# A change to a kernel

A Trainium2 kernel in Tile. Each change is traced through the code before it is run; then its result is given, and at the end why.

## The inputs

From the reference program:

~~~python
D_MODEL = 1024
BATCH = 1
SEQ = 256
DEPTH = 2
N_META = 16
N_A_LAYERS = DEPTH // 2
N_B_LAYERS = DEPTH - N_A_LAYERS
CONV_W = 3
N_HEADS = 8
QK_NOPE_DIM = 128
QK_ROPE_DIM = 64
V_DIM = 128
Q_RANK = 384
KV_RANK = 256
ROPE_THETA = 10000.0
Q_BLOCK = 128
N_GROUPS = 8
EXPERTS_PER_GROUP = 8
N_EXPERTS = N_GROUPS * EXPERTS_PER_GROUP
TOP_K_IN_GROUP = 2
D_EXPERT = 256
EXPERT_BLOCK = 128
NORM_EPS = 1e-6
MIX_WIDTH = 2 * D_MODEL
HEAD_DIM = 128
HGRN_WIDTH = MIX_WIDTH // 2
NSA_WIDTH = MIX_WIDTH - HGRN_WIDTH
HGRN_HEADS = HGRN_WIDTH // HEAD_DIM
NSA_HEADS = NSA_WIDTH // HEAD_DIM
NSA_KV_GROUPS = 2
NSA_HEADS_PER_GROUP = NSA_HEADS // NSA_KV_GROUPS
KV_WIDTH = NSA_KV_GROUPS * HEAD_DIM
N_BRANCHES = 3
HGRN_CHUNK = 64
CMP_BLOCK = 32
CMP_STRIDE = 16
SEL_BLOCK = 64
N_SELECT = 16
WINDOW = 512
ROPE_THETA_2 = 500000.0
ROT_DIM = HEAD_DIM // 4
FORCE_SCORE = 1e4
IN_COLS = sum(IN_SPLITS)
_drawn_inputs = setup_inputs
def setup_inputs(seed=0):
    out = dict(first_inputs(seed))
    for name, value in second_inputs(seed + 1).items():
        if name != "x":
            out[name + "_2"] = value
    return out
def setup_inputs(seed=0):
    import zlib
    import numpy as np
    out = dict(_drawn_inputs(seed))
    spreads = {}
    factors = {'kv_norm_g': 6.676,
     'ckv_norm_g': 6.503,
     'cq_norm_g': 8.0,
     'cmp_pos_k_2': 8.0,
     'cmp_b1_k_2': 64.0,
     'cmp_b1_v_2': 8.0}
    for name, (base, spread) in spreads.items():
        noise = np.random.default_rng([zlib.crc32(name.encode()), seed]).standard_normal(out[name].shape)
        drawn = base * np.exp(spread * noise) if base else spread * noise
        out[name] = __import__('jax').numpy.asarray(drawn.astype(out[name].dtype))
    for name, factor in factors.items():
        out[name] = (out[name] * factor).astype(out[name].dtype)
    return out
~~~

## The kernel

This version passes the check below. Parts that the changes do not touch are left out, as marked.

~~~python
from contextlib import ExitStack, contextmanager
from itertools import chain
import numpy as np
import concourse.bass as bass
import concourse.tile as tile
from concourse import mybir
from concourse.bass import ds
F32 = mybir.dt.float32
BF16 = mybir.dt.bfloat16
F32R = mybir.dt.float32r
I32 = mybir.dt.int32
U32 = mybir.dt.uint32
AF = mybir.ActivationFunctionType
ALU = mybir.AluOpType
AX = mybir.AxisListType
PSUM = bass.MemoryType.PSUM
D = 1024
KT = 8
S = 256
META = 16
T = META + S
TILES = ((0, 16), (16, 128), (144, 128))
NE = 64
FE = 256
CAP = 32
BIG = 512
MAXOV = 16
EPS = 1e-6
NEG = -1e30
WSLOT = KT * T
WBUFS = 20
LEVELS = (64, 32, 16, 8, 4, 2)
SPLITS = (("hq", 1024), ("hf", 1024), ("hi", 1024), ("hz", 1024), ("nq", 1024), ("kc", 256), ("vc", 256),
          ("ks", 256), ("vs", 256), ("kw", 256), ("vw", 256), ("ng", 24), ("nz", 1024))
OFF = {}
# ... lines 36 to 39 left out
def const_arrays():
# ... lines 41 to 48 left out
    c1["iota1"] = np.tile(np.arange(1, CAP + 1)[None], (128, 1))
    c1["emask"] = (p[:, None] // CAP == np.arange(4)[None])
    c1["pcol1"] = p[:, None] + np.ones((1, 1))
    c1["iota64"] = np.tile(np.arange(64)[None], (128, 1))
    c1["thr"] = np.tile(CAP * np.arange(1, 9)[None], (128, 1))
    ev, cv = np.meshgrid(np.arange(64), np.arange(1, 9), indexing="ij")
    c1["ovbase"] = np.tile((ev * BIG + cv * CAP).reshape(1, -1), (128, 1))
# ... lines 56 to 74 left out
    c2["cval"] = np.stack([(p >= 31), np.ones(128)], 1)
    half = 16
    inv = f(500000.0) ** (f(-2.0) * np.arange(half, dtype=f) / f(32))
    for nm, pos in (("b", np.arange(S)), ("c", np.minimum(16 * n + 31, S - 1))):
        ang = (pos.astype(f)[:, None] * inv[None, :]).astype(f)
# ... lines 80 to 100 left out
class Builder:
    def __init__(self, tc, a, out, lays, stop=None, dbg=None):
        self.tc, self.nc, self.a, self.out = tc, tc.nc, a, out
        self.lays = lays
        self.stop, self.dbg = stop, dbg
        self.ev = 0
    def wload(self, src, kt, cols):
        w = self.wp.tile([128, WSLOT], F32, name="w", tag="w")
        v = w[:, :kt * cols].rearrange("p (k c) -> p k c", k=kt)
        self.nc.sync.dma_start(out=v, in_=src.rearrange("(k p) c -> p k c", p=128))
        return v
    def wload_flat(self, src):
        w = self.wp.tile([128, WSLOT], F32, name="w", tag="w")[:, :KT * 256]
        self.nc.sync.dma_start(out=w, in_=src)
        return w
    def wload_four(self, src):
        w = self.wp.tile([128, WSLOT], F32, name="w", tag="w")[:, :KT * 256]
        self.nc.sync.dma_start(out=w.rearrange("p (e k m) -> p e k m", e=4, k=2), in_=src)
        return w
    def half(self, name, dt=F32):
        if name in self.halves:
            return self.halves.pop(name)
        w = self.wp.tile([128, WSLOT], dt, name=name, tag="w")
        self.halves[name] = w[:, 1024:2048]
        return w[:, :1024]
    def slot(self, name, n=T, dt=F32):
        w = self.wp.tile([128, WSLOT], dt, name=name, tag="w")
        return w[:, :KT * n].rearrange("p (k t) -> p k t", k=KT)
    def ahead(self, n):
        while self.plan_i < len(self.plan) and len(self.ready) < n:
            self.ready.append(self.plan[self.plan_i]())
            self.plan_i += 1
    def take(self):
        self.ahead(1)
        w = self.ready.pop(0)
        self.taken += 1
        self.ahead(self.depth)
        return w
    def make_plan(self):
        a, P = self.a, []
        kinds = self.kinds = {}
        def dense(src, c0, n, kind=self.split_w, g=None):
            k = src.shape[0] // 128
            P.append(lambda: self.wload(src[:, c0:c0 + n], k, n))
            kinds[len(P) - 1] = lambda w: kind(w, self.vec[g] if g else None)
        def moe(layer, following):
            for q in range(NE // 4):
                if q == NE // 4 - EARLY:
# ... lines 149 to 166 left out
        def first_mla():
            dense(a["w_dkv"], 0, 256, g="kv")
            dense(a["w_dq"][0], 0, 256, g="mix1")
        moe(0, first_mla)
        dense(a["w_dq"][0], 256, 128, g="mix1")
        dense(a["w_dkv"], 256, 64, self.split_rope, "kv")
        for src, i, n in (("ukv", 0, 1024), ("uq", 0, 384), ("uq", 1, 384), ("uq", 2, 384), ("ukv", 1, 1024), ("uq", 3, 384)):
            if src == "ukv":
                dense(a["w_ukv"], n * i, n, g="ckv")
            else:
                dense(a["w_uq"][0], n * i, n, self.split_heads, "cq0")
        for half in range(2):
            for g in range(2):
                dense(a["w_o"][0, 512 * half:512 * half + 512], 512 * g, 512)
        moe(1, lambda: [dense(a["w_in_2"][0], OFF["hq"] + c, 256) for c in (0, 256)])
        for l in range(2):
            for nm, c0, n in ORDER2[l == 0:]:
# ... lines 184 to 187 left out
                else:
                    for c in range(c0, c0 + n, 256):
                        dense(a["w_in_2"][l], OFF[nm] + c, 256)
            for half in range(2):
                for g in range(4):
                    s = a["w_out_2"][l, 1024 * half:1024 * half + 1024]
                    dense(s, 256 * g, 256)
        self.plan, self.plan_i, self.ready, self.halves = P, 0, [], {}
        self.taken, self.parts = 0, []
        self.depth = DEPTH['conv']
        self.nscr = (1, 6)
    def copy(self, out, in_, eng=None, scale=1.0):
        if eng is None:
            self.ev += 1
            eng = "av"[self.ev % 2]
        if eng == "a":
            f = AF.Copy if isinstance(scale, float) else AF.Identity
            self.nc.scalar.activation(out=out, in_=in_, func=f, scale=scale)
        elif isinstance(scale, float):
            self.nc.vector.tensor_copy(out, in_)
        else:
            self.nc.vector.tensor_scalar(out, in_, scale, None, op0=ALU.mult)
    def mm(self, out, lhsT, rhs, start, stop):
        self.nc.tensor.matmul(out, lhsT, rhs, start=start, stop=stop)
    def bank(self, tag="mm"):
        return self.pp.tile([128, 512], F32, name=tag, tag=tag, bufs=self.banks.get(tag))
    def banked(self, name, **tags):
        self.banks = tags
        return self.tc.tile_pool(name=name, bufs=1, space=PSUM)
    def split(self, x, hi, lo, g=None):
        nc = self.nc
        if g is None:
            nc.scalar.activation(out=hi, in_=x, func=AF.Copy)
            self.sub(lo, x, hi)
            return hi, lo
        for k in range(x.shape[1]):
            col, h = g[:, k:k + 1], hi[:, k].bitcast(F32)
            nc.scalar.activation(out=hi[:, k], in_=x[:, k], func=AF.Identity, scale=col)
            nc.vector.scalar_tensor_tensor(lo[:, k], x[:, k], col, h, op0=ALU.mult, op1=ALU.subtract)
        return hi, lo
    def sub(self, lo, x, hi):
        V, h = self.nc.vector, hi.bitcast(F32)
        if len(x.shape) == 3 and x.shape[1] * x.shape[2] >= 1024:
            m = (x.shape[1] + 1) // 2
            for k in (slice(0, m), slice(m, x.shape[1])):
                V.tensor_tensor(out=lo[:, k], in0=x[:, k], in1=h[:, k], op=ALU.subtract)
        else:
            V.tensor_tensor(out=lo, in0=x, in1=h, op=ALU.subtract)
    def presplit(self, n):
        while len(self.parts) < n and self.taken in self.kinds:
            f = self.kinds[self.taken]
            self.parts.append(f(self.take()))
    def take_split(self):
        self.presplit(2)
        return self.parts.pop(0)
    def split_w(self, w, g):
        K, n = w.shape[1], w.shape[2]
        return self.split(w, *[t[:, :K * n].rearrange("p (k c) -> p k c", k=K) for t in self.pair()], g)
    def pair(self):
        return [self.wp.tile([128, WSLOT], F32R, name="w" + x, tag="w") for x in "hl"]
    def split_heads(self, w, g):
        pair = [t[:, :3 * 384].rearrange("p (k c) -> p k c", k=3) for t in self.pair()]
        src = w.rearrange("p k (h c) -> p k h c", c=192)
        for lo, hi, o in ((0, 128, slice(0, 256)), (128, 192, slice(256, 384))):
            self.split(src[:, :, :, lo:hi], *[t[:, :, o].rearrange("p k (h c) -> p k h c", h=2) for t in pair], g)
        return pair
    def split_rope(self, w, g):
        pair = [self.half("wk", F32R).rearrange("p (k j c) -> p k j c", k=KT, j=2) for _ in range(2)]
        for k in range(KT):
            self.copy(w[:, k], w[:, k], "a", g[:, k:k + 1])
        for j in range(2):
            self.split(w, *[t[:, :, j] for t in pair])
        return [t.rearrange("p k j c -> p k (j c)") for t in pair]
    def dense(self, out, w, x, ws, xs=slice(None), start=True, stop=True):
        K = w[0].shape[1]
        for k in range(K):
            for a, (l, r) in enumerate(((w[0], x[0]), (w[0], x[1]), (w[1], x[0]))):
                self.mm(out, l[:, k, ws], r[:, k, xs], start and k == a == 0, stop and k == K - 1 and a == 2)
    def split_x(self, name, src, n, g=None, new=None):
        l, h = self.slot(name, n, F32R), self.slot(name + "h", n, F32R)
        for k in range(KT):
            x = src[:, k]
            if g is not None:
                x = new("nx", [128, n])
                self.nc.vector.tensor_scalar(x, src[:, k], g[:, k:k + 1], None, op0=ALU.mult)
            self.split(x, h[:, k], l[:, k])
        return h, l
    def sumsq(self, new, src, n, g=None):
        nc = self.nc
        acc, last = new("acc", [128, n]), []
        for k in range(KT):
            sq = acc if k == 0 else new("sq", [128, n])
            nc.scalar.activation(out=sq, in_=src[:, k], func=AF.Square, scale=1.0 if g is None else g[:, k:k + 1])
            if k >= KT - 2:
                last.append(sq)
            elif k:
                nc.vector.tensor_add(acc, acc, sq)
        return [acc] + last
    def total(self, terms, n, tag="mm"):
        ps = self.bank(tag)
        for i, t in enumerate(terms):
            self.mm(ps[:, :n], self.ones, t, i == 0, i == len(terms) - 1)
        return ps[:, :n]
    def column(self, row, tiles, pool, name):
        c = pool.tile([128, len(tiles)], F32, name=name, tag=name)
        p = self.bank()
        for i, (t0, n) in enumerate(tiles):
            self.mm(p[:n, i:i + 1], row[:, t0:t0 + n], self.ident[:, 0:1], True, True)
        for i, (t0, n) in enumerate(tiles):
            self.nc.vector.tensor_copy(c[:n, i:i + 1], p[:n, i:i + 1])
        return c
    def scratch(self, pool):
        def maker(tag, bufs):
            return lambda name, shape: pool.tile(shape, F32, name=name, tag=tag, bufs=bufs)
        return maker("big", self.nscr[0]), maker("small", self.nscr[1])
    def rsqrt(self, new, ss, dim, r=None):
        nc, V = self.nc, self.nc.vector
        sh = list(ss.shape)
        ms = new("ms", sh)
        V.tensor_scalar(ms, ss, 1.0 / dim, EPS, op0=ALU.mult, op1=ALU.add)
        r = new("rstd", sh) if r is None else r
        nc.scalar.activation(out=r, in_=ss, func=AF.Ln, scale=1.0 / dim, bias=self.eps[:sh[0]])
        nc.scalar.activation(out=r, in_=r, func=AF.Exp, scale=-0.5)
        V.tensor_mul(ms, ms, r)
        V.scalar_tensor_tensor(ms, ms, -0.5, r, op0=ALU.mult, op1=ALU.mult)
        V.scalar_tensor_tensor(r, ms, 1.5, r, op0=ALU.add, op1=ALU.mult)
        return r
    @contextmanager
    def in_order(self, *engines, after=False):
        traced = self.nc.cur_bb.bb.instructions
        n = len(traced)
        yield
        for e in engines:
            last = [i for i in traced[:n] if i.engine == e.engine][-1:] if after else []
            mine = last + [i for i in traced[n:] if i.engine == e.engine]
            for a, b in zip(mine, mine[1:]):
                self.tc.add_manual_dep(b, a.name, mybir.DependencyInfo(
                    mybir.DependencyClass.NoSync, mybir.DependencyReason.DATA), reason="in_order")
    def exp_ln(self):
        self.tc.keep_in_program_order(self.nc.scalar.preload_act_table_set("natural_log_exp_and_others"))
    def mark(self, label):
        if MARKS is not None:
            MARKS.append((int(self.nc.get_next_instruction_name().split("-")[1]), label))
    def dump(self, name, ap):
        if self.dbg and name in self.dbg:
            self.nc.sync.dma_start(out=self.dbg[name], in_=ap)
    def build(self):
        nc, tc, a = self.nc, self.tc, self.a
        with ExitStack() as st:
# ... lines 337 to 339 left out
            self.wp = st.enter_context(tc.tile_pool(name="wp", bufs=WBUFS))
            with ExitStack() as s1:
                self.start(st, s1)
                self.conv()
                self.dump("h1", self.hT)
                if self.stop == "conv":
                    return
                self.moe(0)
                self.dump("h2", self.hT)
                if self.stop == "moe0":
                    return
                self.mla()
                self.dump("h3", self.hT)
                if self.stop == "mla":
                    return
                self.moe(1)
                self.dump("h4", self.hT)
                if self.stop == "moe1":
                    return
            self.block2()
    def load_consts(self, pool, i):
        c = pool.tile([128, self.a[f"const{i}"].shape[1]], F32, name=f"const{i}")
        self.nc.sync.dma_start(out=c, in_=self.a[f"const{i}"])
        self.c.update({k: c[:, o:o + n] for k, (o, n) in self.lays[i].items()})
    def start(self, st, s1):
        nc, tc, a = self.nc, self.tc, self.a
        self.kp = kp = st.enter_context(tc.tile_pool(name="kp", bufs=1))
        self.cp = cp = s1.enter_context(tc.tile_pool(name="c1", bufs=1))
        self.c, self.vec = {}, {}
        self.mark("load")
        self.exp_ln()
        self.hT = self.slot("hT")
        with self.banked("ldp", mm=4) as self.pp:
            xs = []
            for i, (t0, n) in enumerate(TILES):
                x = self.half("x")
                nc.sync.dma_start(out=x[:n], in_=a["meta_tokens"] if i == 0 else a["x"][0, t0 - META:t0 - META + n])
                xs.append(x[:n])
# ... lines 378 to 380 left out
            self.eps = kp.tile([128, 1], F32, name="eps")
            nc.vector.memset(self.eps, EPS)
            self.three = kp.tile([128, 1], F32, name="three")
            nc.vector.memset(self.three, 1.5)
            self.load_vectors(0, (
                ("mix", a["norm_mix_g"]), ("ffn", a["norm_ffn_g"]), ("conv", a["conv_w"][0, :, 0, :]),
                ("kv", a["kv_norm_g"]), ("fin", a["final_norm_g"]), ("ckv", a["ckv_norm_g"]), ("cq", a["cq_norm_g"])))
            self.ahead(self.depth)
# ... lines 389 to 393 left out
    def load_vectors(self, i, table):
        nc = self.nc
        raw = self.cp.tile([128, 128], F32, name="raw", tag="raw")
        cols = self.kp.tile([128, 128], F32, name=f"vec{i}")
        o = 0
        for name, v in table:
            L = v.shape[0] if len(v.shape) == 2 else 1
# ... lines 401 to 409 left out
    def start_more(self):
# ... lines 411 to 415 left out
        for l in range(2):
            self.gpk.append(cp.tile([128, KT], F32, name=f"gpk{l}"))
            nc.sync.dma_start(out=self.gpk[l], in_=a["norm_ffn_g"][l].rearrange("(p k) -> p k", k=KT))
        self.gg = self.kp.tile([128, KT], F32, name="gg")
# ... lines 420 to 422 left out
        self.ones16 = cp.tile([128, 128], BF16, name="ones16")
        nc.gpsimd.tensor_copy(self.ones16, self.ones)
        self.before16 = cp.tile([128, 128], BF16, name="before16")
        nc.gpsimd.tensor_copy(self.before16, self.c["before"])
    def only2(self, hT):
        nc, tc = self.nc, self.tc
        with ExitStack() as st:
            self.make_plan()
            self.wp = st.enter_context(tc.tile_pool(name="wp", bufs=WBUFS))
# ... lines 432 to 440 left out
    def add_h(self, k, ps, t0=0):
        self.nc.vector.tensor_add(self.hT[:, k, t0:], self.hT[:, k, t0:], ps)
    def conv(self):
        nc, tc, a = self.nc, self.tc, self.a
        V = nc.vector
        self.mark("conv")
        with tc.tile_pool(name="cv", bufs=1) as cp, self.banked("cvp", mm=5, lg=1, tp=2) as self.pp:
            new = self.scratch(cp)[1]
            hn = self.split_x("hn", self.hT, T, self.vec["mix0"], new)
            self.presplit(2)
            cw = [self.vec[f"conv{s}"] for s in range(3)]
            r, r2 = [cp.tile([128, T], F32, name=nm) for nm in ("r", "r2")]
            yh, yl = self.slot("yh", T, F32R), self.slot("yl", T, F32R)
            for g in range(4):
                if g == 1:
                    self.start_more()
                cs = cp.tile([128, 2, T], F32, name="cs", bufs=2)
                z = cp.tile([128, 2, T + 2], F32, name="z", bufs=2)
# ... lines 459 to 490 left out
    def router(self, layer, new, lgt, tpt):
        nc, V, a = self.nc, self.nc.vector, self.a
        self.layer = layer
        self.tiles = TILES[layer:]
# ... lines 495 to 497 left out
        rt = self.cp.tile([128, KT, 72], F32, name="rt", tag="rt")
        nc.scalar.dma_start(out=rt[:, :, 0:8], in_=a["w_grp"][layer].rearrange("(k p) e -> p k e", p=128))
        nc.scalar.dma_start(out=rt[:, :, 8:72], in_=a["w_exp"][layer].rearrange("(k p) e -> p k e", p=128))
        with self.in_order(V, after=True):
            V.tensor_tensor(out=rt, in0=rt, in1=g[:, :, None].to_broadcast([128, KT, 72]), op=ALU.mult)
        self.hp = [[self.half("hp0" if n < 128 else "hp", F32R).rearrange("t (k p) -> t k p", k=KT) for _ in "hl"]
                   for _, n in self.tiles]
        if b0 == 0:
# ... lines 506 to 525 left out
        lgs = self.cp.tile([72, T], F32, name="lgs", tag="lgs")[:, :nT]
        self.copy(lgs, lg[:72, :nT], "a")
        pl = self.bank(tpt)
        self.L = self.cp.tile([128, 3, 72], F32, name="L", tag="L")
# ... lines 530 to 534 left out
        self.ssum = self.cp.tile([128, 3], F32, name="ssum", tag="ssum")
# ... lines 536 to 544 left out
    def by_tile(self, out, p, n):
        nt, first = len(self.tiles), int(self.b0 == 0)
        if first:
            self.nc.vector.tensor_copy(out[:META, 0], p[:META, 0:n])
        self.nc.vector.tensor_copy(out[:, first:nt], p[:, n * first:n * nt].rearrange("p (i c) -> p i c", c=n))
    def token_major(self, quarter, tag="mm"):
        nc, rest = self.nc, []
        for i, (t0, n) in enumerate(self.tiles):
            p = self.bank(tag)
            for q in range(2):
                nc.tensor.transpose(p[:n, 128 * q:128 * q + 128], self.hT[:, 2 * quarter + q, t0:t0 + n], self.ident)
            hi, lo = [t[:n, :, 32 * quarter:32 * quarter + 32].rearrange("t k p -> t p k") for t in self.hp[i]]
            x = p[:n, :256].rearrange("t (p k) -> t p k", k=8)
            nc.scalar.activation(out=hi, in_=x, func=AF.Copy)
            rest.append(lambda lo=lo, x=x, hi=hi: nc.vector.tensor_tensor(out=lo, in0=x, in1=hi.bitcast(F32), op=ALU.subtract))
        return rest
    def route(self, mp, rp):
        nc, c = self.nc, self.c
        V = nc.vector
        def tl(name, shape, dt=F32):
            p = mp if name in ("cm", "code", "counts", "wt", "g5") else rp
            return p.tile(shape, dt, name=name, tag=name)
        with self.in_order(nc.tensor):
            with self.in_order(V):
                chosen = self.choose(mp, tl)
        return chosen[-1], lambda: self.weigh(tl, *chosen[:-1])
    def keep_busy(self, n):
        p = self.bank("idle")
        for i in range(n):
            self.nc.tensor.transpose(p[:, 128 * (i % 4):128 * (i % 4) + 128], self.ident, self.ident)
    def choose(self, mp, tl):
        nc, c = self.nc, self.c
        V = nc.vector
        tiles, b0, nt, nT = self.tiles, self.b0, len(self.tiles), self.nT
        first = int(tiles[0][1] < 128)
        L = self.L[:, :nt]
# ... lines 581 to 589 left out
        V.tensor_copy(gf, gi[:, :, 0:1])
        oh = tl("oh", [128, nt, 8])
        i64 = c["iota64"]
        V.tensor_tensor(out=oh, in0=i64[:, None, 0:8].to_broadcast([128, nt, 8]),
                        in1=gf.to_broadcast([128, nt, 8]), op=ALU.is_equal)
        tmp = tl("tmp8", [128, nt, 8, 8])
        V.tensor_tensor(out=tmp, in0=L[:, :, 8:72].rearrange("p i (g e) -> p i e g", g=8),
                        in1=oh[:, :, None, :].to_broadcast([128, nt, 8, 8]), op=ALU.mult)
        ein = tl("ein", [128, nt, 8])
        V.tensor_reduce(out=ein, in_=tmp, axis=AX.X, op=ALU.add)
# ... lines 600 to 627 left out
    def weigh(self, tl, oh2, asg, cm, L, gm, em):
        nc, c = self.nc, self.c
        V = nc.vector
        tiles, nt, i64 = self.tiles, len(self.tiles), c["iota64"]
# ... lines 632 to 670 left out
    def select(self, mp, j):
        nt = len(self.tiles)
        sel = mp.tile([128, nt, 8 * CAP], F32R, name="sel", bufs=2)
        sh = [128, nt, 8, CAP]
        self.nc.vector.tensor_tensor(out=sel.rearrange("p i (e c) -> p i e c", e=8),
                                     in0=self.cm[:, :, 8 * j:8 * j + 8, None].to_broadcast(sh),
                                     in1=self.c["iota1"][:, None, None, :].to_broadcast(sh), op=ALU.is_equal)
        return sel
    def overflow(self, mp, counts):
        nc, c = self.nc, self.c
        V = nc.vector
        big = self.slot("ovl", 256).rearrange("p k t -> p (k t)")
        fl, rk, scr = [big[:, 512 * i:512 * i + 512] for i in range(3)]
        fl = fl.rearrange("p (e c) -> p e c", e=NE)
# ... lines 685 to 689 left out
        cnt = mp.tile([1, 1], I32, name="cnt")
        V.tensor_copy(cnt, rk[0:1, NE * 8 - 1:NE * 8])
        V.scalar_tensor_tensor(fl2, rk, c["pcol1"], fl2, op0=ALU.is_equal, op1=ALU.mult)
        ov = mp.tile([128, 2], F32, name="ov")
# ... lines 694 to 702 left out
        ovb = mp.tile([128, MAXOV], F32, name="ovb")
        V.tensor_copy(ovb, p[:, :MAXOV])
        ove = mp.tile([1, MAXOV], I32, name="ove")
        V.tensor_copy(ove, p[0:1, MAXOV:2 * MAXOV])
        return cnt, ovb, ove
    def gather(self, sel, nE, tag="pa", eng=None):
        M = CAP * nE
        xg = self.slot("xg", M)
        kb = 2 if nE > 1 else KT
        for k0 in range(0, KT, kb):
            self.gather2(xg, k0, kb, sel, M, tag, eng)
        return xg
    def gather2(self, xg, k0, kb, sel, M, tag, eng):
        p = self.bank(tag)
        for k in range(k0, k0 + kb):
            pairs = [(i, a) for i in range(len(self.tiles)) for a in range(2)]
            for i, a in pairs:
                self.mm(p[:, M * (k - k0):M * (k - k0) + M], self.hp[i][a][:, k], sel[:, i],
                        (i, a) == pairs[0], (i, a) == pairs[-1])
        for k in range(k0, k0 + kb):
            self.copy(xg[:, k], p[:, M * (k - k0):M * (k - k0) + M], eng, self.gpk[self.layer][:, k:k + 1])
    def enter(self, sel, take):
        xg, ws, pg = self.slot("xg", 8 * CAP), take(), self.bank("pg")
        for i in range(KT // 2 + 1):
            if i < KT // 2:
                self.gather2(xg, 2 * i, 2, sel, 8 * CAP, "pa", "a")
            for k in range(2):
                for e in range(4 if i else 0):
                    r = CAP * e
                    self.mm(pg[r:r + CAP, :256], xg[:, 2 * i - 2 + k, r:r + CAP], ws[i - 1][:, 512 * e + 256 * k:512 * e + 256 * k + 256],
                            i == 1 and k == 0, i == KT // 2 and k == 1)
        return xg, pg
    def gate_up(self, mp, xg, o, rcol, take, nE, pg=None):
        nc = self.nc
        M = CAP * nE
        first = int(pg is not None)
        pg = pg if first else self.bank("pg")
        for j in range(first, 2):
            ws = take()
            for k in range(KT):
                for e in range(nE):
                    r = CAP * e
                    self.mm(pg[r:r + CAP, 256 * j:256 * j + 256], xg[:, k, o + r:o + r + CAP], ws[e][:, 256 * k:256 * k + 256],
                            k == 0, k == KT - 1)
        sg = mp.tile([128, 256], F32, name="sg", tag="sg", bufs=2)
        nc.scalar.activation(out=sg[:M], in_=pg[:M, :256], func=AF.Silu, scale=rcol[:M])
        nc.vector.tensor_tensor(out=sg[:M], in0=sg[:M], in1=pg[:M, 256:], op=ALU.mult)
        return sg
    def down(self, mp, sg, selT, gcol, take, nE, by_expert=False):
        nc = self.nc
        M = CAP * nE
        pt = self.bank("pt")
        for c in range(2):
            nc.tensor.transpose(pt[:, M * c:M * c + M], sg[:M, 128 * c:128 * c + 128], self.ident[:M, :M])
        st = mp.tile([128, 2, 128], F32, name="st", tag="st", bufs=2)
        self.copy(st[:, :, :M], pt[:, :2 * M].rearrange("p (c m) -> p c m", c=2), "v")
        pd = [self.bank("pd") for _ in range(2)]
        ws = take()
        order = [(h, c, e) for h in range(2) for c in range(2) for e in range(nE)]
        if by_expert:
            order.sort(key=lambda x: x[2])
        for h, c, e in order:
            self.mm(pd[h][CAP * e:CAP * e + CAP], st[:, c, CAP * e:CAP * e + CAP], ws[e][:, c, 512 * h:512 * h + 512],
                    c == 0, c == 1)
        if nE > 1:
            oh, ol = [self.half("o", F32R) for _ in "hl"]
        else:
            oh, ol = [self.slot("o1" + x, 128, F32R).rearrange("p k c -> p (k c)") for x in "hl"]
        for h in range(2):
            d = slice(512 * h, 512 * h + 512)
            nc.scalar.activation(out=oh[:M, d], in_=pd[h][:M], func=AF.Identity, scale=gcol[:M])
            nc.vector.scalar_tensor_tensor(ol[:M, d], pd[h][:M], gcol[:M], oh[:M, d].bitcast(F32), op0=ALU.mult, op1=ALU.subtract)
        for k in range(KT):
            p = self.bank("pc")
            for a, o in enumerate((oh, ol)):
                self.mm(p[:, :self.nT], o[:M, 128 * k:128 * k + 128], selT, a == 0, a == 1)
            self.add_h(k, p[:, :self.nT], self.b0)
    def moe(self, layer):
        self.mark(f"route{layer}")
        self.depth = DEPTH["moe"] + layer
        self.ahead(self.depth)
        nc, tc, c = self.nc, self.tc, self.c
        V = nc.vector
        with tc.tile_pool(name="mo", bufs=1) as mp:
            NQ = NE // 4
            four = lambda: [self.take() for _ in range(4)]
            with ExitStack() as st:
                with tc.tile_pool(name="rt", bufs=1) as rp:
                    with self.banked("mop", mm=6, idle=1) as self.pp:
                        sel, weigh = self.route(mp, rp)
                    self.mark(f"experts{layer}")
                    self.pp = st.enter_context(self.banked("moq", pa=2, pg=1, pt=1, pd=2, pc=2))
                    self.depth = DEPTH["experts"]
                    with self.in_order(nc.tensor, after=True):
                        xg, pg = self.enter(sel, four)
                    with self.in_order(V, after=True):
                        code, counts = weigh()
                mq = st.enter_context(tc.tile_pool(name="me", bufs=1))
                with self.in_order(nc.scalar, V, after=True):
                    to = self.slots4(mq, sel, 0)
                for q in range(NQ):
                    last = q == NQ - 1
                    if last:
                        self.depth = DEPTH["over"]
                    with self.in_order(nc.scalar, V, after=True):
                        if q % 2 and not last:
                            sel = self.select(mp, (q + 1) // 2)
                        if not last:
                            nto = self.slots4(mq, sel, q + 1)
                        sg = self.gate_up(mq, xg, 128 * (q % 2), to[2], four, 4, None if q else pg)
                        if last:
                            self.exp_ln()
                        if q % 2 and not last:
                            xg = self.gather(sel, 8)
                        self.down(mq, sg, *to[:2], four, 4, last)
                        to = nto
                    if q == NQ - EARLY - 1:
                        self.presplit(2)
                    if q == 1:
                        over = self.overflow(mq, counts)
                    if q == NQ // 2 - 2:
                        self.depth = DEPTH["mid"]
                    if q == NQ // 2 - 1:
                        self.mark(f"over{layer}")
                        self.overflown(mq, layer, code, over)
                        self.depth = DEPTH["experts"]
                        self.mark(f"experts{layer}b")
    def to_slots(self, mp, sel, m, weigh, cols):
        nc, n = self.nc, self.nT
        p = self.bank("pt")
        for i, (t0, nt) in enumerate(self.tiles):
            o = t0 - self.b0
            nc.tensor.transpose(p[:m, o:o + nt], sel[:nt, i].bitcast(F32), self.ident[:nt, :nt])
        weigh(p[:m, T:T + cols])
        s = mp.tile([128, n], F32R, name="selT", bufs=2)
        self.copy(s[:m], p[:m, :n], "a")
        return s[:m], p[:m, T:T + cols]
    def slots4(self, mp, sel, q):
        V = self.nc.vector
        sel = sel[:, :, 128 * (q % 2):128 * (q % 2) + 128]
        def weigh(out):
            for i, (t0, n) in enumerate(self.tiles):
                self.mm(out, sel[:n, i].bitcast(F32), self.g5[:n, i, q], i == 0, i == len(self.tiles) - 1)
        s, w = self.to_slots(mp, sel, 128, weigh, 5)
        g = mp.tile([128, 6], F32, name="gcol", bufs=3)
        V.scalar_tensor_tensor(g[:, 2:6], w[:, 0:4], 1.0, self.c["emask"], op0=ALU.mult, op1=ALU.mult, accum_out=g[:, 0:1])
        V.tensor_copy(g[:, 1:2], w[:, 4:5])
        return s, g[:, 0:1], g[:, 1:2]
    def overflown(self, mp, layer, code, over):
        nc, tc, c = self.nc, self.tc, self.c
        V = nc.vector
        cnt, ovb, ove = over
        nt = len(self.tiles)
        n = nc.values_load(cnt[0:1, 0:1], min_val=0, max_val=MAXOV)
        with tc.For_i(0, n, 1) as it:
            e = nc.sync.value_load(ove[0:1, ds(it, 1)], min_val=0, max_val=NE - 1)
            base = mp.tile([128, 1], F32, name="base")
            V.tensor_copy(base, ovb[:, ds(it, 1)])
            sel = mp.tile([128, nt, CAP], F32R, name="selo")
            V.tensor_tensor(out=sel, in0=self.cm[:, :, 0:CAP], in1=self.cm[:, :, 0:CAP], op=ALU.not_equal)
            parts = [mp.tile([128, nt, CAP], F32, name=f"selo{j}") for j in (1, 2)]
# ... lines 864 to 872 left out
            def weigh(out):
                for i, (t0, m) in enumerate(self.tiles):
                    for j, s in enumerate(parts):
                        self.mm(out[:, 0:1], s[:m, i], self.wt[:m, i, j:j + 1], i == j == 0, i == nt - 1 and j == 1)
                for i, (t0, m) in enumerate(self.tiles):
                    self.mm(out[:, 1:2], sel[:m, i].bitcast(F32), self.wt[:m, i, 2:3], i == 0, i == nt - 1)
            selT, w = self.to_slots(mp, sel, CAP, weigh, 2)
            g = mp.tile([128, 2], F32, name="gcolo")
# ... lines 881 to 883 left out
    def mla(self):
        nc, tc, c = self.nc, self.tc, self.c
        V = nc.vector
        self.mark("mla")
        self.depth = DEPTH["mla"]
        self.nscr = (1, 6)
        with tc.tile_pool(name="ml", bufs=1) as mp, self.banked("mlp", mm=2, A=3, T=2, O=1) as self.pp:
# ... lines 891 to 895 left out
            row = lambda nm: mp.tile([128, T], F32, name=nm)
            r, r2 = row("r"), row("r2")
            c128 = lambda m: slice(128 * m, 128 * m + 128)
            def latent(name, hl, K, cols, t0=0):
                h, l = hl[:, 0], hl[:, 1]
                n = T - t0
                terms, m = [], 0
# ... lines 903 to 919 left out
                return (h, l), f
            two = lambda name, K, n=T: self.slot(name, n, F32R)[:, :2 * K].rearrange("p (i k) t -> p i k t", i=2)
            ckv, rk = latent("ckv", two("ckv", 2), 2, (2,))
            cq, rq = latent("cq", two("cq", 3, S), 3, (2, 1), META)
# ... lines 924 to 926 left out
            kr = mp.tile([128, 1, T], F32, name="kr")
            V.tensor_mul(kr[:, 0], p[:, :T], r)
            self.rope_a(mp, kr, 1, 0)
            rkc = self.column(rk, TILES, mp, "rkc")
            kn = self.slot("kn")
            v = [mp.tile([16, D], F32, name="v0")] + [self.half("v") for _ in range(2)]
            qn = self.slot("qn", S)
            qr = mp.tile([128, 4, S], F32, name="qr")
            oT = self.slot("oT", S, F32R)
            oh = self.slot("oh", S, F32R)
            self.mark("mla_attn")
            def ukv(g):
# ... lines 939 to 952 left out
            def uq(g):
                w = self.take_split()
                for j in range(3):
                    p = self.bank()
                    self.dense(p[:, :S], w, cq, c128(j))
                    V.tensor_mul(qn[:, 2 * g + j] if j < 2 else qr[:, g], p[:, :S], rq)
                    yield
                self.rope_a(mp, qr[:, g:g + 1], 1, META)
                yield
            def wo(half):
                for c in range(2):
                    w = self.take_split()
                    for j in range(4):
                        p = self.bank()
                        self.dense(p[:, :S], w, [t[:, 4 * half:4 * half + 4] for t in (oh, oT)], c128(j))
                        self.add_h(4 * c + j, p[:, :S], META)
                        yield
            def scores(h):
                ro = 64 * (h % 2)
                ps = [self.bank("A"), self.bank("A")]
                out = []
                for i, (t0, n) in enumerate(TILES[1:]):
                    ke = t0 + n
                    p = ps[i][:, :ke]
                    self.mm(p, qn[:, h, t0 - META:t0 - META + n], kn[:, h, :ke], True, False)
                    self.mm(p, qr[ro:ro + 64, h // 2, t0 - META:t0 - META + n], kr[ro:ro + 64, 0, :ke], False, True)
                    out.append(self.softmax(mp, p, c["mask"][:n, 144 - t0:144 - t0 + ke], sc, n, ke))
                return out
            def attend(h, prs):
                ptA, ptB = self.bank("T"), self.bank("T")
                for i, (t0, n) in enumerate(TILES[1:]):
                    pr, sm = prs[i]
                    rc = mp.tile([128, 1], F32, name="rc", bufs=4)
# ... lines 986 to 993 left out
                sB = mp.tile([128, 384], F32, name="sB", bufs=2)
# ... lines 995 to 997 left out
            def pv(h, sA, sB):
                po = self.bank("O")
                hs = slice(128 * h, 128 * h + 128)
                self.mm(po[:, :S], v[0][:, hs], sA, True, False)
                self.mm(po[:, :S], v[1][:, hs], sB[:, :256], False, False)
                self.mm(po[:, 128:S], v[2][:, hs], sB[:, 256:], False, True)
                nc.scalar.activation(out=oh[:, h], in_=po[:, :S], func=AF.Copy)
                V.tensor_tensor(out=oT[:, h], in0=po[:, :S], in1=oh[:, h].bitcast(F32), op=ALU.subtract)
            for g in (ukv(0), uq(0)):
                for _ in g:
# ... lines 1008 to 1034 left out
    def softmax(self, mp, s, mask, sc, n, m):
        nc = self.nc
        small = self.scratch(mp)[1]
        t = small("sm_t", [128, T])
        mx = mp.tile([128, 1], F32, name="sm_m", tag="sm_m", bufs=6)
        nc.vector.tensor_tensor_reduce(out=t[:n, :m], in0=s, in1=mask, scale=-sc, scalar=3e38, op0=ALU.add,
                                       op1=ALU.min, accum_out=mx[:n])
        pr = small("sm_p", [128, T])
        sm = mp.tile([128, 1], F32, name="sm_s", tag="sm_s", bufs=6)
        nc.scalar.activation(out=pr[:n, :m], in_=t[:n, :m], func=AF.Exp, scale=-1.0, bias=mx[:n], accum_out=sm[:n])
        return pr[:n, :m], sm[:n]
    def rope_a(self, mp, x, n, t0):
        V, c = self.nc.vector, self.c
        m = T - t0
        for i in range(n):
            p = self.bank()
            self.mm(p[:, :m], c["perm"], x[:, i], True, True)
            t = self.scratch(mp)[1]("ropet", [128, m])
            V.tensor_mul(t, p[:, :m], c["sina"][:, t0:])
            V.tensor_mul(x[:, i], x[:, i], c["cosa"][:, t0:])
            V.tensor_add(x[:, i], x[:, i], t)
    def act_tile(self, name):
        return self.slot(name, S)
    def scaled(self, out, p, r):
        self.nc.vector.tensor_tensor(out=out, in0=p, in1=r[:, None, :].to_broadcast(list(p.shape)), op=ALU.mult)
    def proj_f(self, n, fn, tag="mm"):
        for c in range(0, n, 256):
            w = self.take_split()
            p = self.bank(tag)
            for j in range(2):
                self.dense(p[:, S * j:S * j + S], w, self.xn, slice(128 * j, 128 * j + 128))
            fn(c // 128, p.rearrange("p (j t) -> p j t", j=2))
            yield
    def proj_t(self, n, fn):
        for c in range(0, n, 256):
            w = self.take_split()
            p = self.bank()
            for b in range(2):
                self.dense(p[:, 256 * b:256 * b + 256], self.xn, w, slice(128 * b, 128 * b + 128))
            fn(c, p.rearrange("p (b c) -> p b c", b=2))
            yield
    def block2(self):
        nc, tc, a = self.nc, self.tc, self.a
        with ExitStack() as st:
            cp = self.bp = st.enter_context(tc.tile_pool(name="c2", bufs=1))
            self.load_consts(cp, 2)
            self.nscr = (2, 6)
            for l in range(2):
                self.layer2(l)
    def lower_bounds(self, cp):
        nc, V = self.nc, self.nc.vector
        t = lambda n: cp.tile([128, KT], F32, name=n)
# ... lines 1087 to 1110 left out
    def layer2(self, l):
        nc, tc, a, c = self.nc, self.tc, self.a, self.c
        V = nc.vector
        self.depth = DEPTH["b2"]
        with tc.tile_pool(name="b2", bufs=1) as mp, self.banked("b2p", mm=2, A=3, T=2, O=1) as self.pp:
            tl = lambda n, sh, **k: mp.tile(sh, F32, name=n, tag=n, **k)
# ... lines 1117 to 1136 left out
            else:
                x2 = self.x2
                xg, yg, yf, r = self.parted
                with self.in_order(nc.scalar):
                    self.presplit(1)
                    xl, xh = self.slot("xn", S, F32R), self.slot("xnh", S, F32R)
                    for k in range(KT):
                        V.tensor_mul(yg[:, k], yg[:, k], r)
# ... lines 1145 to 1190 left out
            def run(*gens):
                for g in gens:
                    for _ in g:
                        pass
            def weave(main, fill, n=1):
                for _ in main:
                    for _ in range(n):
                        next(fill, None)
            def by_tokens(out, p):
                for b in range(2):
                    self.copy(out[:, b], p[:, b], None, rc[:, b:b + 1])
            pf = lambda o: self.proj_f(512, lambda m, p: forget(m + o, p))
            pq = lambda o: self.proj_f(512, lambda m, p: self.scaled(q[:, m + o:m + o + 2], p, R))
            hi = self.act_tile("hi").rearrange("p k t -> p (k t)").rearrange("p (b c) -> p b c", b=2)
            oh = self.act_tile("oh")
            first = self.proj_f(512, lambda m, p: self.copy(q[:, m:m + 2], p))
            next(first)
# ... lines 1208 to 1216 left out
            fill = chain(pf(4), pq(4), self.proj_t(1024, lambda o, p: by_tokens(hi[:, :, o:o + 256], p)))
            weave(self.hgrn(mp, 0, lf, kk, q, hi, oh, gout), fill)
            run(fill)
            if l == 0:
# ... lines 1221 to 1224 left out
            kcat = tl("kcat", [128, 2, 528])
            kv4 = self.slot("kv4", 256)
            vs, vw, *kc = [kv4[:, 2 * i:2 * i + 2] for i in range(4)]
            vcmp = tl("vcmp", [16, 2, 128])
# ... lines 1229 to 1233 left out
            def turned(out, p):
                t = big("ropeb", [32, 2, S])
                V.stream_shuffle(out=t, in_=p[:32], mask=[(i + 16) % 32 for i in range(32)])
                self.scaled(out, p, rcos)
                V.tensor_tensor(out=t, in0=t, in1=bc(rsin, S), op=ALU.mult)
                V.tensor_add(out[:32], out[:32], t)
# ... lines 1240 to 1255 left out
            def gates():
                with self.in_order(nc.scalar, V, after=True):
                    w = self.split(wng, *[mp.tile([128, KT, 24], F32R, name="wng" + x) for x in "hl"])
# ... lines 1259 to 1279 left out
            def mixed():
                for s in (d, g, d, ck, g, d, ck, d, g, ck, cv, d, ck, cv, d, cv, d, cv):
                    next(s, None)
                    if s is d:
                        yield
            fill = mixed()
            weave(self.hgrn(mp, 1, lf, kk, q, hi, oh, gout), fill)
            run(fill)
            self.mark(f"cmp{l}")
# ... lines 1289 to 1293 left out
            def gate_h():
                zsh, zsl = self.slot("zsh", S, F32R), self.slot("zsl", S, F32R)
                for z in (zh, zn):
                    nc.scalar.activation(out=z, in_=z, func=AF.Silu)
                self.exp_ln()
                for k in range(KT):
                    V.tensor_mul(zh[:, k], zh[:, k], oh[:, k])
                    self.split(zh[:, k], zsh[:, k], zsl[:, k])
                yield from out_half((zsh, zsl), lambda g, p: self.copy(y[g], p))
            def out_half(z, fn):
                for g in range(4):
                    w = self.take_split()
                    p = self.bank()
                    for j in range(2):
                        self.dense(p[:, 256 * j:256 * j + 256], *((z, w) if l else (w, z)), slice(128 * j, 128 * j + 128))
                    fn(g, p.rearrange("p (j t) -> p j t", j=2))
                    yield
# ... lines 1311 to 1315 left out
            self.mark(f"out{l}")
            znh, znl = self.slot("znh", S, F32R), self.slot("znl", S, F32R)
            for k in range(KT):
                V.tensor_mul(zn[:, k], zn[:, k], on[:, k])
                self.split(zn[:, k], znh[:, k], znl[:, k])
            if l == 0:
# ... lines 1322 to 1327 left out
                def add(g, p):
                    V.tensor_add(y[g], y[g], p)
                    for k in (2 * g, 2 * g + 1):
                        nc.scalar.activation(out=yg[:, k], in_=yf[:, k], func=AF.Identity, scale=gy[:, k:k + 1])
                run(out_half((znh, znl), add))
                r = self.rsqrt(small, self.total(self.sumsq(small, yf, S), S), D, self.bp.tile([128, S], F32, name="rpost"))
                self.parted = xg, yg, yf, r
                return
            grow = self.half("grow")
            for h in range(2):
                p = self.bank("A")
# ... lines 1339 to 1350 left out
            def add(g, p):
                V.tensor_add(y[g], y[g], p)
                for b in range(2):
                    nc.scalar.activation(out=small("sq", [128, S]), in_=y[g][:, b], func=AF.Square, accum_out=ss[:, b, g:g + 1])
                V.tensor_tensor(out=y[g], in0=y[g], in1=grow[:, None, 256 * g:256 * g + 256].to_broadcast([128, 2, 256]),
                                        op=ALU.mult)
# ... lines 1357 to 1365 left out
    def rope_b(self, mp, x, cos, sin, n, m):
        V = self.nc.vector
        t = self.scratch(mp)[0]("ropeb", [32, n, m])
        V.stream_shuffle(out=t, in_=x, mask=[(i + 16) % 32 for i in range(32)])
        V.tensor_tensor(out=t, in0=t, in1=sin, op=ALU.mult)
        V.tensor_tensor(out=x, in0=x, in1=cos, op=ALU.mult)
        V.tensor_add(x, x, t)
    def compress(self, mp, kv, cw):
# ... lines 1374 to 1377 left out
        posT = mp.tile([128, 32], F32, name="posT", tag="posT", bufs=2)
        self.copy(posT, p[:, :32])
        F = self.half("F").rearrange("p (l g n) -> p l g n", l=32, g=2)
# ... lines 1381 to 1394 left out
        part = mp.tile([128, 128], F32, name="cpart", tag="cpart", bufs=2)
# ... lines 1396 to 1398 left out
        nb = mp.tile([128, 1], F32, name="nb1", tag="nb1", bufs=2)
        V.tensor_scalar(nb, b1, -1.0, None, op0=ALU.mult)
        e = mp.tile([128, 32], F32, name="ce", tag="ce", bufs=2)
# ... lines 1402 to 1407 left out
    def hgrn(self, mp, g, lf, kk, q, hi, z, gout):
        nc, V, c = self.nc, self.nc.vector, self.c
        tl = lambda n, sh, **k: mp.tile(sh, F32, name=n, tag=n, **k)
# ... lines 1411 to 1415 left out
        AT = self.wp.tile([128, WSLOT], F32, name="AT", tag="w")[:, :1536].rearrange("p (i h t) -> p i h t", i=3, h=4)
        blocks = lambda x: [x[:, :, 128:256], x[:, :, 0:128]]
        fl = lambda x: x.rearrange("p h t -> p (h t)")
        K0, K1 = [self.half("qk").rearrange("p (h t) -> p h t", h=4) for _ in range(2)]
        nc.scalar.activation(out=fl(K0), in_=fl(kg), func=AF.Exp, scale=-1.0)
        V.tensor_tensor(out=fl(kg), in0=fl(kg), in1=b, op=ALU.add)
# ... lines 1422 to 1432 left out
        def scale(L):
            E = self.half("qk")
# ... lines 1435 to 1495 left out
    def nsa(self, mp, nq, kcat, vcmp, vs, vw, ga, on):
        nc, V, c = self.nc, self.nc.vector, self.c
        tl = lambda n, sh, **k: mp.tile(sh, F32, name=n, tag=n, **k)
        big, small = self.scratch(mp)
        sc = 128 ** -0.5
        def scores(h):
            g, out = h // 4, []
            sm, mx = tl("nsm", [128, 2, 3], bufs=2), tl("nmx", [128, 2, 3], bufs=2)
            for b in range(2):
# ... lines 1505 to 1511 left out
                P = []
# ... lines 1513 to 1517 left out
                    nc.scalar.activation(out=t, in_=t, func=AF.Exp, scale=-1.0, bias=mx[:, b, br:br + 1],
                                         accum_out=sm[:, b, br:br + 1])
                    P.append(t)
                out.append(P)
            V.tensor_scalar(sm, sm, 1e-30, None, op0=ALU.max)
            V.reciprocal(out=sm, in_=sm)
            V.tensor_mul(sm, sm, ga[:, :, 3 * h:3 * h + 3])
            for b in range(2):
                for br in range(3):
                    self.copy(out[b][br], out[b][br], "v" if br == 2 else "a", sm[:, b, br:br + 1])
            return out
        def attend(h, Ps):
            g = h // 4
            pS, pW = self.bank("T"), self.bank("T")
            for b, P in enumerate(Ps):
                nc.tensor.transpose((pS, pW)[b][:16, 384:512], P[0], self.ident)
                for br, pt in ((1, pS), (2, pW)):
                    for j in range(b + 1):
                        nc.tensor.transpose(pt[:, 128 * b + 128 * j:128 * b + 128 * j + 128],
                                            P[br][:, 128 * j:128 * j + 128], self.ident)
            tc_, tS, tW = small("ntc", [16, S]), big("ntS", [128, 384]), big("ntW", [128, 384])
            self.copy(tS, pS[:, :384], "a")
            self.copy(tW, pW[:, :384], "a")
            for b, pt in enumerate((pS, pW)):
                self.copy(tc_[:, 128 * b:128 * b + 128], pt[:16, 384:512], "a")
            return tc_, tS, tW
        def pv(h, tc_, tS, tW):
            g = h // 4
            po = self.bank("O")
            vg = slice(128 * g, 128 * g + 128)
            self.mm(po[:, :S], vcmp[:, g], tc_, True, False)
            for v, t, last in ((vs, tS, False), (vw, tW, True)):
                self.mm(po[:, :S], v[:, 0, vg], t[:, :S], False, False)
                self.mm(po[:, 128:S], v[:, 1, vg], t[:, S:], False, last)
            self.copy(on[:, h], po[:, :S])
        pr = scores(0)
        yield
        for h in range(8):
            nxt = scores(h + 1) if h < 7 else None
            yield
            t = attend(h, pr)
            yield
            pv(h, *t)
            pr = nxt
ORDER2 = (("hq", 0, 512), ("hf", 0, 512), ("hf", 512, 512), ("hq", 512, 512), ("hi", 0, 1024), ("kc", 0, 256), ("vc", 0, 256),
          ("ks", 0, 256), ("cmpk", 0, 0), ("kw", 0, 256), ("vs", 0, 256), ("cmpv", 0, 0), ("vw", 0, 256),
          ("nq", 0, 1024), ("hz", 0, 1024), ("nz", 0, 1024))
EARLY = 2
DEPTH = {"conv": 5, "over": 7, "moe": 14, "experts": 8, "mid": 8, "mla": 3, "b2": 2}
MANUAL = False
MARKS = None
INS = ['x', 'meta_tokens', 'norm_mix_g', 'norm_ffn_g', 'conv_w_in', 'conv_w', 'conv_w_out', 'kv_norm_g', 'w_dkv',
       'ckv_norm_g', 'w_ukv', 'w_dq', 'cq_norm_g', 'w_uq', 'w_o', 'w_grp', 'w_exp', 'w_gate', 'w_up', 'w_down',
       'final_norm_g', 'pre_norm_2', 'post_norm_2', 'w_in_2', 'hgrn_lb_logits_2', 'hgrn_out_norm_2',
       'cmp_pos_k_2', 'cmp_w1_k_2', 'cmp_b1_k_2', 'cmp_w2_k_2', 'cmp_pos_v_2', 'cmp_w1_v_2', 'cmp_b1_v_2',
       'cmp_w2_v_2', 'w_out_2']
def kernel(**inputs):
    import concourse.bacc as _bacc
    import concourse.tile as _tile
    from concourse.bass_utils import run_bass_kernel_spmd as _run
    tables = const_arrays()
    host = {n: np.ascontiguousarray(inputs[n]) for n in INS}
    host.update({f"const{i}": t for i, (t, _) in enumerate(tables)})
    nc = _bacc.Bacc("TRN2", target_bir_lowering=False, num_devices=1)
    arrays, aps = {}, {}
    for n, v in host.items():
        arrays[f"in_{n}_dram"] = v
        aps[n] = nc.dram_tensor(f"in_{n}_dram", v.shape, mybir.dt.from_np(v.dtype), kind="ExternalInput").ap()
    out = nc.dram_tensor("out_0_dram", (S, D), F32, kind="ExternalOutput").ap()
    with _tile.TileContext(nc) as tc:
        Builder(tc, aps, out, [lay for _, lay in tables]).build()
    r = _run(nc, [arrays], core_ids=[0])
    return np.asarray(r.results[0]["out_0_dram"]).reshape(1, S, D)
~~~

## The check

Each version is built for the chip and then run in the instruction-level simulator with its race detector on. The run must end, and the outputs must be finite and agree with the reference within bounds. A version can fail by a data race, a semaphore race, a deadlock, NaN or inf, wrong values, a read of memory that it has not written, or a refusal by the build. The simulator fills memory that was never written with NaN and refuses most reads of bytes that still belong to an earlier tile. Tile gives a tile its slot at its first write; tiles of one tag take their slots in the order in which the code first writes them, while other ready work may be reordered; a deadlock over slots is found when the kernel is built. The race detector takes semaphore waits and drains, with what follows from them, as order. Queue order serves between TensorE's matmuls and transposes, except in the row-tile case below; on another engine it does not order a compute instruction's write after an earlier compute instruction's read, whatever the distance. It also counts as data races, when nothing orders them, two engines on one PSUM bank and 32-partition quadrant, reads included; two matmuls from different row tiles of one tiling mode into one bank and quadrant; and two Pool instructions in which different Q7 cores both read or both write the same 16 partitions, the cores being counted from each operand's start partition. A wait on an engine's compute instruction covers its earlier compute instructions. Most reads of SBUF or PSUM bytes last written under another tensor's name are refused, padding included.

## Change 1, to the kernel above

~~~diff
--- before.py
+++ after.py
@@ -1563,7 +1563,7 @@
           ("ks", 0, 256), ("cmpk", 0, 0), ("kw", 0, 256), ("vs", 0, 256), ("cmpv", 0, 0), ("vw", 0, 256),
           ("nq", 0, 1024), ("hz", 0, 1024), ("nz", 0, 1024))
 EARLY = 2
-DEPTH = {"conv": 5, "over": 7, "moe": 14, "experts": 8, "mid": 8, "mla": 3, "b2": 2}
+DEPTH = {"conv": 5, "over": 7, "moe": 15, "experts": 8, "mid": 10, "mla": 3, "b2": 2}
 MANUAL = False
 MARKS = None
 INS = ['x', 'meta_tokens', 'norm_mix_g', 'norm_ffn_g', 'conv_w_in', 'conv_w', 'conv_w_out', 'kv_norm_g', 'w_dkv',
~~~

### Trace

1. The diff has one hunk, on the `DEPTH` line. "moe" goes from 14 to 15 and "mid" from 8 to 10. Both feed `self.depth`, the prefetch count in `ahead`. They touch only tag "w" of pool `wp` (`WBUFS = 20` slots of `[128, WSLOT]` fp32). No shape, index, PSUM bank or instruction operand changes.

2. Space: the pool stays at 20 slots of 8·272·4 = 8704 bytes per partition, whatever the depth. SBUF use does not grow. The question is whether the slot count suffices.

3. How depth acts: `take` does `self.ready.pop(0)` and then `self.ahead(self.depth)`. After each take, `depth` loaded tiles wait in `ready`, plus the one just taken. Each is first written by its `nc.sync.dma_start`, and tiles of tag "w" are first written in code order. Any later "w" tile (`slot`, `half`, `pair`) therefore gets its slot behind those loads. If all 20 slots hold tiles whose readers need a tile still without a slot, the build finds a cycle.

4. Values: the plan is consumed in order through `pop(0)`, so depth moves loads earlier but does not change which weight meets which matmul. `self.taken` and `kinds` are indexed by plan position and stay as they were. Wrong values and unwritten reads do not follow from this hunk.

5. "moe": `self.depth = DEPTH["moe"] + layer`, then `self.ahead(self.depth)`. Layer 0 goes from 14 to 15 and layer 1 from 15 to 16. `route` has no printed take, so `ready` holds 16 loads in layer 1 until `enter`.

6. Other live "w" tiles at that point in layer 1:
- `hT`: one slot, still updated by `add_h` in `down`.
- `hp`: `self.tiles = TILES[1:]` gives two tiles, each with a hi and a lo half named "hp". Four `half` calls make 2 slots, read by every `gather2`.
- Total: 16 + 1 + 2 = 19.

7. `enter` runs `xg, ws, pg = self.slot("xg", 8 * CAP), take(), ...` with depth now 8. Four pops leave 12 in `ready`, above 8, so no new load is issued. `xg` is first written in `gather2` and takes slot 20. The first gate matmuls read `xg` and `ws[0]`, and the four gate tiles are released as i goes 1 to 4. On the printed lines this fits with nothing to spare, against 19 before the change. If the `hp` writes (`token_major`, whose caller is left out) come before these loads, nothing changes in this count.

8. Layer 0: 15 loads + `hT` + `hp0` (1 slot) + `hp` (2 slots) = 19, and `xg` makes 20. The old value gave 19. Both layers are full and neither is over. The bodies of `router`, `choose` and `weigh` are partly left out, so further "w" tiles there cannot be counted.

9. Rest of q = 0, layer 1: the up take leaves 8 in `ready`. In `down`, four pops each refill to 8. Live tiles are `hT`, 2 `hp`, `xg`, 4 down weights, 8 ready and one "o" slot, which is 17. This stays under 20.

10. "mid": set after q = 6 (`NQ // 2 - 2`), so it governs q = 7 and then `overflown`. In q = 7, `gate_up` takes four gate tiles and refills to 10. Layer 0 then holds `hT`, 3 `hp`, `xg`, "ovl" (made at q = 1, its printed readers local to `overflow`), 4 current and 10 ready, 19 without "ovl". Later loads wait only for earlier weight tiles, whose matmuls need no new slot.

11. Still q = 7: the new `xg = self.gather(sel, 8)` is written after the up take. Live at that point are `hT`, 3 `hp`, 10 ready and the new `xg`, which is 15, since the old `xg` and the up weights free themselves. In `down` there are 4 current, 10 ready, `hT`, 3 `hp`, `xg` and "o", which is 20. The "o" tile is read and released after the down matmuls free their weights. This fits, and would fit one higher.

12. `overflown` opens `tc.For_i(0, n, 1)` with tiles live across the loop: `hT`, 3 `hp`, `xg` and 10 ready, 15 in layer 0 (13 before). That leaves 5 slots for the body, and nothing outside the loop is released during it. With nE = 1, the printed helpers would use `xg`, gate, up and down weights, "o1h" and "o1l". The peak needed at once is `xg` plus a weight, then a weight plus two "o1" tiles, about 3 to 4, if slots recycle inside the body. Without recycling it would be 6, above 5. The loads and calls in the body are left out, and the Trainium skill does not say how slots recycle inside a loop.

13. Weighing: races, bad values and space refusals do not arise from a prefetch count. The only hazard is a slot deadlock at build. The riskiest new point is `xg` at step 7, which takes slot 20 of 20. It is closed by `self.depth = DEPTH["experts"]` before `enter`, which stops further loads. The loop at step 12 keeps 5 free slots, with its body unseen. No printed count exceeds 20, so a pass is forecast narrowly, with deadlock the alternative.

Verdict before the run: it passes the check (chance of passing: 56 in 100).

### Result

The version deadlocked.

~~~text
DeadlockException: Deadlock detected!
Tile xg_3318 (needed by I-3265, BassTileLoopBlock from kernel.py::857) is waiting for a slot of tag 'w' of pool 'wp' (bufs=20); only 15 of that tag's slots are held (by hT_65, hp0_1089, hp_1090, hp_1091, w_3043, w_3045, w_3079, w_3081, w_3083, w_3085, w_3190, w_3192, w_3194, w_3196, xg_3122), but this control-flow block can't start until as many are free as its body uses.
If the tiles on a line above must be live at the same time, raise bufs= for their tag or give some of them another tag.
  line 1587, in kernel: with _tile.TileContext(nc) as tc:
~~~

## Trying a fix

Step 12 holds the fault: the message's 15 held slots leave 5 of 20 for the loop at line 857, and `xg_3318` waits. The body likely uses 6. Packing "o1h" and "o1l" into one slot saves one and keeps "mid" at 10.

~~~diff
--- before.py
+++ after.py
@@ -765,8 +765,5 @@
             self.mm(pd[h][CAP * e:CAP * e + CAP], st[:, c, CAP * e:CAP * e + CAP], ws[e][:, c, 512 * h:512 * h + 512],
                     c == 0, c == 1)
-        if nE > 1:
-            oh, ol = [self.half("o", F32R) for _ in "hl"]
-        else:
-            oh, ol = [self.slot("o1" + x, 128, F32R).rearrange("p k c -> p (k c)") for x in "hl"]
+        oh, ol = [self.half("o", F32R) for _ in "hl"]
         for h in range(2):
             d = slice(512 * h, 512 * h + 512)
~~~

With `half("o", F32R)` the body uses `xg`, three weight tiles and one "o" tile, likely 5 slots against 5 free in layer 0 and 6 in layer 1. Each half holds the 1024 columns needed, and the four-expert path already uses this form. Both halves are taken inside the body, so none leaks out. The risk is a further "w" tile in the left-out lines, or a hidden shortage in layer 1, where 16 loads wait. Chance of passing: 77 in 100.

The patched version passed the check.

The patched version passed. The try guessed at the left-out loop lines when it put the body at 6; failing with 5 free and passing after one slot was saved bears that out. The patch cures the fault for the check and keeps both new depths. The two halves now free their slot together, and layer 0 has no slot to spare; `"mid": 9` would free one more there, untested. It was not run on a chip.

## Why change 1 failed

The deciding rule comes from the message: the block "can't start until as many are free as its body uses". In layer 0 the tiles held across `tc.For_i(0, n, 1)` and the tiles of the body must therefore fit in the 20 slots together. With `"mid": 8`, 13 were held and 7 were free for a body of six, which protected these lines.

On a chip. The build stops while the instructions are being ordered, so no program exists and nothing reaches a chip.

The trace in hindsight. Step 12 reached the place and counted correctly: 15 tiles live across the loop, 5 slots left, and "Without recycling it would be 6, above 5." It then allowed for "about 3 to 4, if slots recycle inside the body", which no printed line supports. Step 13 carried that unchecked assumption into a pass and named `xg` at step 7 as the riskiest point. That point fitted: the patched version keeps `"moe": 15`.

With one of two readings giving a certain build failure, the loop belonged first in the ranking. "No printed count exceeds 20" is false under that reading: 15 + 6 = 21.

Step 10's "19 without "ovl"" equals its listed tiles (1 + 3 + 1 + 4 + 10) and stands.

To carry over. When a prefetch depth rises ahead of a `tc.For_i` block that shares a pool tag, add the tiles held across the loop to every tile of that tag that the body allocates, with no reuse inside the body, and compare the sum with `bufs`.
